# A change to a kernel

A Trainium2 kernel in Tile. Each change is traced through the code before it is run; then its result is given, and at the end why.

## The inputs

From the reference program:

~~~python
D_MODEL = 2048
BATCH = 1
SEQ = 256
DEPTH = 2
N_META = 16
EPS = 1e-6
ATT_HEADS = 8
QK_NOPE = 128
QK_ROPE = 64
V_DIM = 128
Q_LORA = 512
KV_LORA = 256
ROPE_THETA = 10000.0
Q_BLOCK = 128
ATT_WIDTH = ATT_HEADS * V_DIM
SSM_GROUP = 16
SSM_WIDTH = D_MODEL - ATT_WIDTH
SSM_GROUPS = SSM_WIDTH // SSM_GROUP
SSM_STATE = 64
DT_MIN = 1e-3
DT_MAX = 1e-1
MIX_WIDTH = ATT_WIDTH + SSM_WIDTH
IN_COLS = Q_LORA + KV_LORA + QK_ROPE + SSM_WIDTH
D_FF = 5632
N_EXPERTS = 8
TOP_K = 2
D_FF_EXPERT = 1408
N_DENSE = (DEPTH + 1) // 2
N_MOE = DEPTH // 2
kernel_name = "hybrid_mla_s5_moe_encoder"
F32 = jnp.float32
~~~

The reference program's inputs, by name, type and shape:

~~~text
x: float32 [1, 256, 2048]
meta_tokens: float32 [16, 2048]
mix_norm: float32 [2, 2048]
w_in: float32 [2, 2048, 1856]
q_norm: float32 [2, 512]
w_uq: float32 [2, 512, 1536]
kv_norm: float32 [2, 256]
w_ukv: float32 [2, 256, 2048]
ssm_lambda_re: float32 [2, 2, 64, 64]
ssm_lambda_im: float32 [2, 2, 64, 64]
ssm_log_step: float32 [2, 2, 64]
ssm_b_re: float32 [2, 2, 64, 64, 16]
ssm_b_im: float32 [2, 2, 64, 64, 16]
ssm_c_re: float32 [2, 2, 64, 16, 64]
ssm_c_im: float32 [2, 2, 64, 16, 64]
ssm_d: float32 [2, 1024]
ssm_w_glu: float32 [2, 1024, 1024]
attn_out_norm: float32 [2, 1024]
ssm_out_norm: float32 [2, 1024]
w_out: float32 [2, 2048, 2048]
ffn_norm: float32 [2, 2048]
dense_w_gate: float32 [1, 2048, 5632]
dense_w_up: float32 [1, 2048, 5632]
dense_w_down: float32 [1, 5632, 2048]
moe_router: float32 [1, 2048, 8]
moe_w_gate: float32 [1, 8, 2048, 1408]
moe_w_up: float32 [1, 8, 2048, 1408]
moe_w_down: float32 [1, 8, 1408, 2048]
final_norm: float32 [2048]
~~~

## The kernel

This version passes the check below. Parts that the changes do not touch are left out, as marked.

~~~python
import math
from contextlib import ExitStack
import numpy as np
import concourse.bass as bass
import concourse.tile as tile
from concourse import mybir
F32 = mybir.dt.float32
F32R = mybir.dt.float32r
I32 = mybir.dt.int32
AF = mybir.ActivationFunctionType
OP = mybir.AluOpType
AX = mybir.AxisListType
D, L, NMETA = 2048, 272, 16
KD = D // 128
# ... lines 15 to 18 left out
NE, FE, FET = 8, 1408, 11
NG = 64
NC = 68
TC = 4
NQ = NG // 2
# ... lines 24 to 30 stand in the diff
PACEV, PACEW = 12000.0, 12000.0
AHEADF = 1
DEEP = 1
PTV = 2
LEAD = {"prep0": 800.0, "v0": 1200.0, "w0": 1350.0, "scan0": 1200.0,
        "prep1": 400.0, "v1": 800.0, "w1": 700.0, "scan1": 1200.0, "gate": 2125.0}
RAW_BUFS, SPL_BUFS = 5, 3
BLK = 1024
KTS = [(0, 128), (128, 128), (256, 16)]
QSCALE = 192.0 ** -0.5
MLOW, MTOK, MTRI, MIO = 0, 64, 72, 200
# ... lines 42 to 47 left out
GN = {"mix": 0, "ffn": 16, "q": 32, "kv": 36, "att": 38, "ssm": 46}
# ... lines 49 to 54 left out
class Arena:
# ... lines 56 to 58 left out
    def get(self, shape, p=128, top=False):
        w = int(np.prod(shape))
        w2 = (w + 15) // 16 * 16
        gaps, at = [], 0
        for a, b in sorted(self.live) + [(self.n, self.n)]:
            if a - at >= w2:
                gaps.append((at, a))
            at = max(at, b)
        assert gaps, ("arena full", shape, self.n, sorted(self.live))
        at = gaps[-1][1] - w2 if top else gaps[0][0]
        self.live.append((at, at + w2))
        self.peak = max(self.peak, sum(b - a for a, b in self.live))
        v = self.t[:p, at:at + w]
        if len(shape) > 1:
            names = " ".join(f"d{i}" for i in range(len(shape)))
            v = v.rearrange(f"p ({names}) -> p {names}", **{f"d{i}": s for i, s in enumerate(shape)})
        return Held(self, (at, at + w2), v)
    def room(self, *ws):
        live = list(self.live)
        for w in ws:
# ... lines 79 to 86 left out
            live.append((at, at + w))
        return True
class Held:
# ... lines 90 to 93 left out
    def free(self):
        self.arena.live.remove(self.span)
class Top:
    def __init__(self, arena):
        self.a = arena
    def get(self, shape, p=128):
        return self.a.get(shape, p, top=True)
class Ring:
    def __init__(self, arena, n, shape, p=128):
# ... lines 103 to 108 left out
    def free(self):
        for h in self.h:
            h.free()
class Stream:
    def __init__(self, nc, s, blocks, raw, wh, wl):
        self.nc, self.s, self.b, self.wh, self.wl = nc, s, blocks, wh, wl
        self.raw, self.room, self.buf = raw, [(t, len(blocks)) for t in raw], {}
# ... lines 116 to 118 left out
        self.old, self.turn, self.quiet = None, 0, False
    def ring(self, lo, i):
        if i < self.turn:
            r = self.old[lo]
            return r[i % len(r)][:, :self.b[i][1]]
        r = (self.wh, self.wl)[lo]
        return r[(i - self.turn) % len(r)][:, :self.b[i][1]]
    def deeper(self, wh, wl):
        assert self.old is None
        n = self.turn = self.nh
        self.old = self.wh, self.wl
        self.wh, self.wl = ([x] + [r[(n + j) % len(r)] for j in range(len(r))]
                            for x, r in ((wh, self.wh), (wl, self.wl)))
# ... lines 132 to 135 left out
    def place(self):
        while self.nr < self.nd and (self.cur - self.hold > self.nr if self.b[self.nr][2] else self.nl > self.nr):
            self.room.append(self.buf.pop(self.nr))
# ... lines 139 to 147 left out
    def high(self):
        i = self.nh
        if not self.b[i][2]:
            self.nc.scalar.activation(self.ring(0, i), self.src(i), AF.Copy)
        self.nh += 1
    def low(self):
        i = self.nl
        if not self.b[i][2]:
            self.nc.vector.tensor_tensor(self.ring(1, i), self.src(i),
                                         self.ring(0, i).bitcast(F32), op=OP.subtract)
        self.nl += 1
    def start(self):
        for _ in self.raw:
            self.load()
    def tend(self):
        m, n = self.s.m, len(self.b)
        now = self.s.now() + (-1e9 if self.quiet else self.slack)
        if self.nl < self.nh and (self.b[self.nl][2] or m.ready(self.ring(0, self.nl)) <= now + 300):
            self.low()
        if self.nh < min(n, self.nd, self.cur + len(self.wh) - self.hold):
            if self.b[self.nh][2] or (m.clear(self.ring(0, self.nh)) <= now
                                      and m.ready(self.src(self.nh)) <= now):
                self.high()
        while self.nd < n:
            p = self.place()
            if p is None or m.clear(p) > now + 500:
                break
            self.load()
    def take(self, n, hold=0):
        self.hold = hold
        if self.cur < 0 or self.off + n > self.b[self.cur][1]:
            assert self.cur < 0 or self.off == self.b[self.cur][1]
            self.cur += 1
            self.off = 0
            while self.nl <= self.cur:
                while self.nd <= self.cur:
                    self.load()
                if self.nh <= self.cur:
                    self.high()
                self.low()
        self.tend()
        i, a = self.cur, self.off
        self.off += n
        if self.b[i][2]:
# ... lines 192 to 200 stand in the diff
    def where(self, ap):
        tn = ap.tensor
        name = tn.name
        key = (name, ap.offset, tuple(tuple(x) for x in ap.ap))
        if key in self.units:
            return self.units[key]
        if name not in self.mem:
            if isinstance(tn, bass.DRamTensorHandle):
                self.mem[name] = None
            else:
                n = int(np.prod(tn.shape))
# ... lines 212 to 214 left out
        else:
            pat = [tuple(x) for x in ap.ap]
            n, off = self.mem[name][2], ap.offset
            sb = bass.MemoryType.DRAM not in str(ap.space)
            if sb:
                row = n // tn.shape[0]
# ... lines 221 to 229 left out
            for i, (st, c) in enumerate(pat):
                if st == 0 or c == 1:
                    continue
                if i == len(pat) - 1 and st == 1:
                    run = c
                    continue
# ... lines 236 to 239 left out
            if u[-1] - u[0] == len(u) - 1:
                u = slice(int(u[0]), int(u[-1]) + 1)
# ... lines 242 to 253 left out
    def run(self, eng, cost, ins, outs, name=""):
# ... lines 255 to 259 left out
        for ap in outs:
            n, u = self.where(ap)
            if u is not None:
                w, r, _ = self.mem[n]
                t = max(t, r[u].max())
                if eng != "PE":
                    t = max(t, w[u].max())
        if eng == "PE" and t:
# ... lines 268 to 284 left out
    def dma(self, q, out, *ins):
# ... lines 286 to 289 left out
        t = max(t, self.t["DGE"]) if q != "pool" else t
        e = t + (500.0 if q != "pool" else 600.0)
        self.q[q] = e
        if q != "pool":
            self.t["DGE"] = e
        d = max(self.t["DMA"], e + 650.0) + size_all(out) / 90.0
        self.t["DMA"] = d
        self.mark("DMA", d, ins, [out])
        if self.log is not None:
            self.log.append(("DMA", d - size_all(out) / 90.0, d, "dma"))
        return d + 960.0
def size_all(ap):
    n = 1
    for x in ap.shape:
        n *= x
    return n
def size(ap):
    n = 1
    for x in ap.shape[1:]:
        n *= x
    return n
class Eng:
    def __init__(self, eng, model, tag, cost):
        self.eng, self.m, self.tag, self.cost = eng, model, tag, cost
    def __getattr__(self, name):
        f = getattr(self.eng, name)
        if name == "dma_start":
            def d(out, in_):
                f(out, in_)
                return self.m.dma(self.tag, out, in_)
            return d
        if name == "indirect_dma_start":
            def x(**k):
                f(**k)
                self.m.dma(self.tag, k["out"], k["in_"], k["in_offset"].ap)
            return x
        if self.cost is None:
            return f
        def g(*a, **k):
            ops = [x for x in a if isinstance(x, bass.AP)]
            ins = ops[1:] + [x for n, x in k.items() if isinstance(x, bass.AP) and n != "accum_out"]
            outs = ops[:1] + ([k["accum_out"]] if "accum_out" in k else [])
            self.m.run(self.tag, self.cost(name, ops, k), ins, outs, name)
            return f(*a, **k)
        return g
def psum(ap):
    return bass.MemoryType.PSUM in str(ap.space)
def pe_cost(name, a, k):
    n = size(a[0])
# ... lines 339 to 342 left out
    return 2 * max(107.0, n / 1.2 + 2)
def dve_cost(name, a, k):
    n = size(a[0]) if name != "tensor_reduce" else size(a[1])
    f = 65.0 + (63.0 if any(psum(x) for x in a) else 0.0)
# ... lines 347 to 352 stand in the diff
        m = sched.m
        self.vector = Eng(nc.vector, m, "DVE", dve_cost)
        self.scalar = Eng(nc.scalar, m, "ACT", act_cost)
# ... lines 356 to 361 stand in the diff
    def __init__(self):
        self.m = Model()
        self.side = []
        self.lead = dict(LEAD)
        self.idle = 0
# ... lines 367 to 372 stand in the diff
            return w()
        return self.now() >= w
    def now(self):
        return self.m.t["PE"]
    def add(self, gen, urgent=None):
        self.side.append([gen, None, urgent])
# ... lines 379 to 385 left out
    def run(self, gen=None):
        main = [gen, None] if gen is not None else None
        while True:
# ... lines 389 to 396 left out
            for t in list(self.side):
                if t[2] and not t[2]():
                    continue
                while self.ready(t[1]):
# ... lines 401 to 412 left out
            if not did:
                self.m.t["PE"] += 100.0
# ... lines 415 to 418 left out
    def where(self, tasks):
        out = []
        for g, w in tasks:
            while getattr(g, "gi_yieldfrom", None) is not None:
                g = g.gi_yieldfrom
            out.append((g.__name__, g.gi_frame.f_lineno if g.gi_frame else None, w))
        return out
    def soon(self, margin=600.0):
        return max(self.m.t["DVE"], self.m.t["ACT"]) + margin
class Kern:
    def __init__(self, ctx, tc, A, out, dbg=None):
# ... lines 430 to 432 left out
        self.pp = ctx.enter_context(tc.tile_pool(name="persist", bufs=1))
        ps = ctx.enter_context(tc.tile_pool(name="psum", bufs=1, space=bass.MemoryType.PSUM))
# ... lines 435 to 439 left out
        self.escr = [dp.tile([NG, 16, 112], F32, name=f"escr{l}") for l in range(2)]
# ... lines 441 to 443 left out
        self.xtok = dp.tile([256, D], F32, name="xtok")
        self.h = self.pp.tile([128, KD, L], F32, name="h")
# ... lines 446 to 449 left out
        self.XH = self.pp.tile([128, KD, L], F32R, name="XH")
        self.XL = self.pp.tile([128, KD, L], F32R, name="XL")
        self.Wt = self.pp.tile([128, 1280], F32, name="Wp")
        self.Wp = self.Wt[:, :2 * (TC + 2) * NG].rearrange("p (r s g) -> p r s g", r=2, s=TC + 2)
        self.L8 = self.pp.tile([128, 2, 2, NG], F32, name="L8")
# ... lines 455 to 457 left out
        raw = [self.pp.tile([128, BLK], F32, name=f"raw{i}") for i in range(RAW_BUFS)]
        wh = [self.pp.tile([128, BLK], F32R, name=f"wh{i}") for i in range(SPL_BUFS)]
        wl = [self.pp.tile([128, BLK], F32R, name=f"wl{i}") for i in range(SPL_BUFS)]
        self.S = Stream(nc, self.s, self.blocks(), raw, wh, wl)
        self.pend = []
        self.nsq = self.nsum = 0
        self.acc = None
# ... lines 465 to 477 left out
    def grab(self):
        yield lambda: len(self.avail) > 0
        if self.patient:
            yield lambda: len(self.avail) > 0 and self.s.m.clear(self.avail[0]) <= self.s.now() + 200
        return self.avail.pop(0)
    def drop(self, bank):
        self.avail.append(bank)
# ... lines 485 to 492 left out
        return Arena(p.tile([128, n], dtype, name="fa" if dtype == F32 else "ra"), n)
    def arenas(self, ctx, f32, f32r):
        return self.arena(ctx, f32, F32), self.arena(ctx, f32r, F32R)
    def blocks(self):
# ... lines 497 to 503 stand in the diff
        def add(ap):
            for i in range(ap.shape[0]):
                out.append((ap[i], ap.shape[2], False))
        add(A["w_moe_g"][0, 8:16])
# ... lines 508 to 515 left out
    def rdy(self, *aps):
        return self.s.m.ready(*aps) + 200.0
# ... lines 518 to 525 left out
    def gemm(self, ps, kt, xh, xl, wait=None):
        nc = self.nc
        for k in range(kt):
            if wait:
                yield wait(k)
            self.flush_ready()
            if xl is None:
                nc.tensor.matmul(ps, self.S.take(128), xh(k), start=(k == 0), stop=(k == kt - 1))
                yield None
                continue
            wh, wl = self.S.take(128)
            nc.tensor.matmul(ps, wh, xh(k), start=(k == 0), stop=False)
            nc.tensor.matmul(ps, wh, xl(k), start=False, stop=False)
            nc.tensor.matmul(ps, wl, xh(k), start=False, stop=(k == kt - 1))
            yield None
    def sq_acc(self, ps, src, width, k, kt, acc=None):
        n = src.shape[-1]
        self.nsq += 1
        while self.pend and self.nsq - self.nsum > 2:
            self.pend.pop(0)[0]()
        if acc is not None:
            acc = acc[:, :n]
            if k == 0:
                self.flush()
        s = acc if acc is not None and k == 0 else self.sq.next()[:, :n]
        self.nc.scalar.activation(s, src, AF.Square, scale=float(width ** -0.5))
        def add():
            self.nsum += 1
            self.nc.tensor.matmul(ps[:, :n], self.ones, s, start=(k == 0), stop=(k == kt - 1))
        def total():
            self.nsum += 1
            self.nc.tensor.matmul(ps[:, :n], self.ones, acc, start=True, stop=True)
# ... lines 558 to 564 stand in the diff
        self.later(add if acc is None else join, s)
    def later(self, f, *aps):
        self.pend.append((f, aps))
    def flush(self, n=0):
        while len(self.pend) > n:
            self.pend.pop(0)[0]()
    def flush_ready(self):
        while self.pend and self.rdy(*self.pend[0][1]) <= self.s.now():
            self.pend.pop(0)[0]()
    def rstd(self, ps, n, dst):
        self.flush()
        self.nc.scalar.activation(dst, ps[:, :n], AF.Sqrt, bias=self.eps[:, 0:1])
        self.nc.vector.reciprocal(dst, dst)
    def summed(self):
        while self.nsum < self.nsq:
            want = self.nsq
            def done():
                self.flush_ready()
                return self.nsum >= want
# ... lines 584 to 591 left out
    def hilo(self, hi, lo, src, g, now=False):
        self.nc.scalar.activation(hi, src, AF.Copy, scale=g)
        def low():
            self.nc.vector.scalar_tensor_tensor(lo, src, g, hi.bitcast(F32), op0=OP.mult, op1=OP.subtract)
        if now:
            low()
        else:
            self.later(low, hi)
    def gain(self, l, name, k):
        c = l * GNL + GN[name] + k
        return self.gn[:, c:c + 1]
    def feed_on(self, l, name, ks, c0, ps):
        for k in ks:
            src = self.h[:, k, c0:]
            hi, lo = self.XH[:, k, c0:], self.XL[:, k, c0:]
            g = self.gain(l, name, k)
            yield lambda: self.nsq - self.nsum < 3
            self.nc.scalar.activation(hi, src, AF.Copy, scale=g)
            self.sq_acc(ps, src, D, k, KD, self.acc)
            yield self.s.m.ready(hi)
            self.nc.vector.scalar_tensor_tensor(lo, src, g, hi.bitcast(F32), op0=OP.mult, op1=OP.subtract)
            self.fed = k + 1
    def feed(self, l, name, k, c0, ps):
        src = self.h[:, k, c0:]
        self.hilo(self.XH[:, k, c0:], self.XL[:, k, c0:], src, self.gain(l, name, k))
# ... lines 617 to 622 stand in the diff
        nc.vector.memset(self.eps[:, 0:1], EPS)
        nc.vector.memset(self.eps[:, 1:2], math.pi / 2)
        nc.gpsimd.memset(self.Wt, 0.0)
        nc.scalar.dma_start(self.gn, A["gn"])
        nc.scalar.activation(self.tmp.next()[:, :1], self.eps[:, 0:1], AF.Sin)
        for a, b, n in ((0, 2, 1), (2, 4, 0), (4, 8, 1), (8, 12, 1), (12, 16, 2)):
            nc.scalar.dma_start(self.h[:, a:b], A["hT"][:, a:b])
            for _ in range(n):
                self.S.load()
    def exp_(self, l, F, x, shape, need_m1):
        nc = self.nc
        n, r, a, p = (F.get(shape, 64) for _ in range(4))
# ... lines 635 to 637 left out
        nc.vector.tensor_scalar(n.ap, n.ap, mag, None, op0=OP.subtract)
# ... lines 639 to 646 left out
        e = F.get(shape, 64)
        nc.vector.scalar_tensor_tensor(e.ap, a.ap, 1.0, p.ap, op0=OP.add, op1=OP.mult)
        m = None
        if need_m1:
            m = F.get(shape, 64)
            nc.vector.tensor_tensor(m.ap, a.ap, p.ap, op=OP.mult)
            nc.vector.scalar_tensor_tensor(m.ap, p.ap, -1.0, m.ap, op0=OP.add, op1=OP.add)
        for t in (n, r, a, p):
            t.free()
        return e, m
    def prep(self, l, F):
        nc, A = self.nc, self.A
        TT, V = nc.vector.tensor_tensor, nc.vector
        F = Top(F)
# ... lines 661 to 665 left out
        dt, _ = yield from self.exp_(l, F, par[:, 256:258], [2], False)
# ... lines 667 to 671 left out
        TT(v2(a.ap), v2(lre), dtb, op=OP.mult)
        TT(v2(th.ap), v2(lim), dtb, op=OP.mult)
# ... lines 674 to 677 left out
        V.tensor_scalar(k.ap, k.ap, mag, None, op0=OP.subtract)
# ... lines 679 to 689 left out
        nc.scalar.activation(sh.ap, th.ap, AF.Sin, scale=0.5)
        nc.scalar.activation(cs.ap, k.ap, AF.Sin, scale=-1.0, bias=self.eps[:64, 1:2])
        yield f"prep{l}"
        P = F.get([2, TC + 1, 2, 128], 64)
# ... lines 694 to 696 left out
        TT(t1.ap, em1.ap, cs.ap, op=OP.mult)
        TT(t2.ap, sh.ap, sh.ap, op=OP.mult)
        V.scalar_tensor_tensor(dr.ap, t2.ap, -2.0, t1.ap, op0=OP.mult, op1=OP.add)
        TT(li, e.ap, sn.ap, op=OP.mult)
# ... lines 701 to 704 left out
        TT(t1.ap, lre, lre, op=OP.mult)
        TT(t2.ap, lim, lim, op=OP.mult)
        TT(den.ap, t1.ap, t2.ap, op=OP.add)
# ... lines 708 to 710 left out
        TT(t1.ap, dr.ap, lre, op=OP.mult)
        TT(t2.ap, li, lim, op=OP.mult)
        TT(t1.ap, t1.ap, t2.ap, op=OP.add)
        TT(br.ap, t1.ap, den.ap, op=OP.mult)
        TT(t1.ap, li, lre, op=OP.mult)
        TT(t2.ap, dr.ap, lim, op=OP.mult)
        TT(t1.ap, t1.ap, t2.ap, op=OP.subtract)
        TT(bi.ap, t1.ap, den.ap, op=OP.mult)
# ... lines 719 to 806 left out
        TT = self.nc.vector.tensor_tensor
        yield self.rdy(pb, bt)
        yield f"v{l}"
        TT(v, pb, bt, op=OP.mult)
# ... lines 811 to 836 left out
        st = self.st
# ... lines 838 to 843 left out
        st = self.st
# ... lines 845 to 856 left out
    def ssm_x(self, l, F):
        nc, st = self.nc, self.st
# ... lines 859 to 870 left out
        for qb in range(4):
# ... lines 872 to 874 left out
            for q in range(0, 8, VG):
# ... lines 876 to 878 left out
                for i in range(VG):
# ... lines 880 to 888 left out
                    nc.scalar.activation(X[0:64, :, :, g::NQ].rearrange("p s r h -> p r h s"),
                                         ps[0:64, :, :, 0:NC - 1], AF.Copy)
                    nc.scalar.activation(X[64:128, ::-1, :, g::NQ].rearrange("p s r h -> p r h s"),
                                         ps[64:128, :, :, 1:NC], AF.Copy)
# ... lines 893 to 895 left out
    def ssm_scan(self, l, F):
        nc, st = self.nc, self.st
        TT = nc.vector.tensor_tensor
# ... lines 899 to 901 left out
        t1, t2 = F.get([2, NG], top=True), F.get([2, NG], top=True)
# ... lines 903 to 908 left out
        t1.free()
        t2.free()
        st["tX"] = self.rdy(X.ap)
        self.flags.add(("scan", l))
    def ssm_h(self, l, F):
        nc, st = self.nc, self.st
# ... lines 915 to 922 left out
        for T in TORD:
            for a in (0, 4):
# ... lines 925 to 928 left out
                nc.scalar.activation(t[0:64, :, :, 1:NC],
                                     X[0:64, :, :, g:g + 4].rearrange("p s r g -> p g r s"), AF.Copy)
                nc.vector.tensor_copy(t[64:128, :, :, 0:NC - 1],
                                      X[64:128, ::-1, :, g:g + 4].rearrange("p s r g -> p g r s"))
                st["hq"].append((t, self.rdy(t)))
# ... lines 934 to 940 stand in the diff
        ns = (2 * 2 * G * S * 16, 2 * 256, 2 * G * 128, 2 * G * S * 16, G * S * 16, NG, G * 16)
        n = sum((x + 15) // 16 * 16 for x in ns)
        yield lambda: F.room(n)
        own = F.get([n], top=True)
# ... lines 945 to 948 left out
        d2, Dd = f.get([NG], 16), f.get([G, 16], 16)
# ... lines 950 to 952 left out
        def load(g0, n, ring, name):
            t = ring.next()
            w = t.shape[2] * t.shape[3]
# ... lines 956 to 962 left out
        def toep(b, w):
# ... lines 964 to 974 left out
            nc.scalar.activation(e, ps, AF.Copy)
            self.drop(bank)
            yield self.rdy(e)
            g0 = first(b)
# ... lines 979 to 987 stand in the diff
                                  e[0:16, :, 0:TC].rearrange("p g s c -> p g (s c)"))
                nc.sync.dma_start(rows(self.escr[l], off, [[112, 16], [16 * 112, G], [1, x]]),
                                  e[32:48, :, 2:S - 1].rearrange("p g s c -> p g (s c)"))
                kept["e"] += 1
# ... lines 992 to 994 left out
        def spread(T):
            hf, qb = divmod(T, 4)
            for j in range(TC):
                nc.sync.dma_start(rows(self.mscr[l], (qb * 128 + 64 * hf + j) * 512, [[TC * 512, 16], [64, 8], [1, 64]]),
# ... lines 999 to 1001 left out
        for b in range(NB):
            if pace:
                yield self.s.now() + pace
# ... lines 1005 to 1009 left out
            w = rw.next()
            yield self.s.m.clear(w)
            def p(r):
                return (self.Wp[:, r, :, g0:g0 + G].rearrange("p s (g o) -> p s g o", o=1)
# ... lines 1014 to 1030 stand in the diff
                dst = self.wscr[l][T].rearrange("p (a r m) -> p a r m", a=8 // G, r=2)
                nc.sync.dma_start(dst[:, g0 % 8 // G], w[:, :, 1:TC + 1].rearrange("p r s g c -> p r (s g c)"))
                kept["w"] += 1
                if (g0 + G) % 8 == 0:
                    self.tW[l].add(T)
# ... lines 1036 to 1040 left out
            if (b + 1) * G % 8 == 0 and (b + 1) * G // 8 + 1 < NG // 8:
# ... lines 1042 to 1046 left out
        own.free()
    def ssm_w(self, l, F):
        st = self.st
# ... lines 1050 to 1053 left out
        rw, rm = Ring(F, 3, [8 // GW[l], 2, TC, GW[l], 16]), Ring(F, 2, [8, 16 * TC])
# ... lines 1055 to 1067 left out
    def ssm_y(self, l, F):
        nc, st = self.nc, self.st
        q0 = NMETA if l else 0
        N, k0 = L - q0, q0 // TC
        yield self.has("scan", l)
        yield lambda: "rh" in st and self.R is not None and F.room(8 * N, 512, 512) and self.R.room(8 * N, 8 * N)
        R = self.R
        g_ = st["g"] = F.get([8, N], top=True)
        gh, gl = st["gh"], st["gl"] = R.get([8, N]), R.get([8, N])
        ry = Ring(F, 2, [TC, 8, 16], NC)
        idn = self.cst[:NC, CI:CI + NC]
        def turn(T, y, t):
            yield t
            bank = yield from self.grab()
            ps = bank[:, :L].rearrange("p (t k) -> p t k", t=TC)
            for j in range(TC):
                nc.tensor.transpose(ps[:, j], y[:, j].rearrange("p g c -> p (g c)"), idn)
            nc.scalar.activation(g_[:, T].rearrange("p (k t) -> p t k", t=TC), ps[:, :, k0:], AF.Gelu_apprx_tanh)
            self.drop(bank)
            nc.scalar.activation(gh[:, T], g_[:, T], AF.Copy)
            yield self.rdy(gh[:, T])
            nc.vector.tensor_tensor(gl[:, T], g_[:, T], gh[:, T].bitcast(F32), op=OP.subtract)
            st["nT"] += 1
        st["nT"] = 0
        for i, T in enumerate(TORD):
# ... lines 1093 to 1098 left out
            ps = bank[:NC].rearrange("p (g t c) -> p g t c", g=8, t=TC)
# ... lines 1100 to 1117 left out
        for r in (ry, st["rh"], st["U"], st["X"]) + st["rw"]:
            r.free()
        self.flags.add(("Y", l))
    def ahead(self, l, F):
        yield from self.prep(l, F)
        def put_v(b, v):
            n = VG * 256
            a = b * n % 1024
            def put():
                self.nc.sync.dma_start(self.vscr[b * n // 1024][:, a:a + n], v.rearrange("p g r m -> p (g r m)"))
                kept.append(b)
            self.post(put, v)
        kept = []
        def pace(b):
            return self.s.now() + PACEV * VG / 4, lambda: len(kept) >= b
# ... lines 1133 to 1138 left out
        ps = bank[:, :n]
# ... lines 1140 to 1145 left out
    def latent(self, l, ps, n, src, hi, lo, name, kt, r):
# ... lines 1147 to 1153 left out
        if hi is None:
            for m in range(kt):
                V.scalar_tensor_tensor(src[:, m], src[:, m], self.gain(l, name, m), r, op0=OP.mult, op1=OP.mult)
# ... lines 1157 to 1161 left out
        for m in range(kt):
            self.nc.scalar.activation(hi[:, m, :n], src[:, m], AF.Copy, scale=self.gain(l, name, m))
        for m in range(kt):
            yield self.rdy(hi[:, m, :n])
            V.scalar_tensor_tensor(lo[:, m, :n], src[:, m], self.gain(l, name, m), hi[:, m, :n].bitcast(F32),
                                   op0=OP.mult, op1=OP.subtract)
        self.st["t" + name] = self.rdy(lo[:, :, :n])
        self.flags.add((name, l))
    def mixer(self, l, F, R, swap=None):
        nc = self.nc
        TT = nc.vector.tensor_tensor
        q0 = NMETA if l else 0
        N = L - q0
        XH, XL = self.XH, self.XL
        raw = l == 0
        E = R if raw else F
        self.R = None if raw else R
        st = self.st = {"sc": 0, "nu": 0}
        add = self.s.add
        add(self.attention(l, F, N, q0))
        add(self.ssm_x(l, F), (lambda: st["sc"] >= XHEAD) if l else None)
        add(self.ssm_scan(l, F))
        add(self.ssm_h(l, F))
        add(self.ssm_y(l, F))
        add(self.ssm_w(l, F))
        add(self.ssm_v1(l, F) if l else self.ssm_v0(l, F))
# ... lines 1188 to 1205 stand in the diff
            self.flags.add(("u", l, T))
        rin_r = r_in.ap.rearrange("p (k j) -> p j k", j=TC)[:, ::-1]
        pre = []
# ... lines 1209 to 1228 stand in the diff
            TT(ue, ps.rearrange("p (k j) -> p j k", j=TC)[:, ::-1], rin_r, op=OP.mult)
            self.post(lambda: put_u(T, ue), ue)
        for i, T in enumerate(TORD):
            yield from u_tile(i, T)
        if raw:
            cqh, cql, ckh, ckl = cqf, None, ckf, None
# ... lines 1235 to 1239 left out
        cq, ck = pair(cqh, cql), pair(ckh, ckl, slice(0, L))
        def ap(t):
            return None if t is None or raw else t.ap
        nq = self.psum("n")
        for m in range(4):
            ps = self.psum("m")[:, :N]
            yield from self.gemm(ps, KD, *xq)
# ... lines 1247 to 1253 stand in the diff
        for m in range(2):
            ps = self.psum("m")[:, :L]
# ... lines 1256 to 1272 stand in the diff
        vv, v3 = E.get([2, 1024]), E.get([2, 128])
        nq = 2 if raw else 1 + DEEP
        rqn, rkn = Ring(F, nq, [N]), Ring(F, nq, [L])
        st["kpe"], st["qr"], st["vv"], st["v3"] = kpe, qr, vv, v3
        st["rings"] = Ring(E, 6 if raw else 2 + 2 * DEEP, [L]), Ring(F, 2, [3, N]), Ring(E, 8, [4])
# ... lines 1278 to 1284 left out
        for m in range(4):
            ps = self.psum("m")[:, :N]
            yield from self.gemm(ps, 4, *cq)
            yield lambda: m < 2 or m - 2 in st["rope"]
            t = rqr.next()
            nc.scalar.activation(t, ps, AF.Copy)
            add(self.rope(qr[:, m], t, q0, N, lambda m=m: roped(m)))
        yield st["tkv"]
        w = [self.S.take(1024, k) for k in range(2)]
        for i, (a, n) in enumerate(KTS):
            for c in range(2):
                ps = self.psum("m")
                for k in range(2):
                    if raw:
# ... lines 1299 to 1301 left out
                        continue
                    wh, wl = w[k][0][:, c * 512:c * 512 + 512], w[k][1][:, c * 512:c * 512 + 512]
                    nc.tensor.matmul(ps, ckh[:, k, a:a + 128], wh, start=(k == 0), stop=False)
                    nc.tensor.matmul(ps, ckl[:, k, a:a + 128], wh, start=False, stop=False)
                    nc.tensor.matmul(ps, ckh[:, k, a:a + 128], wl, start=False, stop=(k == 1))
                    yield None
                if i < 2:
                    nc.scalar.activation(vv[:, i, c * 512:c * 512 + 512], ps, AF.Copy)
                    continue
                for j in range(4):
                    nc.scalar.activation(v3[32 * j:32 * j + n, c], ps[:n, j * 128:j * 128 + 128], AF.Copy)
        for h in range(HEADS):
            yield lambda: h - st["sc"] < nq
            q, k = rqn.next(), rkn.next()
            ps = self.psum("m")[:, :N]
            yield from self.gemm(ps, 4, *cq)
            nc.scalar.activation(q, ps, AF.Copy)
            ps = self.psum("m")[:, :L]
            yield from self.gemm(ps, 2, *ck)
            nc.scalar.activation(k, ps, AF.Copy)
            st["qk"][h] = q, k, self.rdy(q, k)
        yield self.has("att", l)
        for t in (cqh, ckh) + (() if raw else (cql, ckl)) + (kr, kpe, qr, vv, v3, rqn, rkn, rqr):
            t.free()
# ... lines 1326 to 1329 left out
        yield from self.w_out(l, 0, q0, ra.ap, None, ("ra", l))
        ra.free()
        yield self.has("Y", l)
        self.dump("ath", XH[:, :8])
        self.dump("atl", XL[:, :8])
# ... lines 1335 to 1341 stand in the diff
            t = self.tmp.next()[:, :N]
            nc.scalar.activation(t, ps, AF.Sigmoid)
# ... lines 1344 to 1350 stand in the diff
        yield from self.w_all(0, F, GW[0], 0)
    def mixer_end(self, l, F):
        q0 = NMETA if l else 0
        rs = F.get([L - q0])
        self.s.add(self.norm(self.ns, L - q0, rs.ap, ("rs", l)))
        self.nps = self.psum("n")
        yield from self.w_out(l, 1, q0, rs.ap, self.nps, ("rs", l))
        rs.free()
    def w_out(self, l, half, q0, r, nps, flag):
        nc = self.nc
        XH, XL = self.XH, self.XL
        N = L - q0
        for m in range(KD):
            self.S.quiet = half and l and m == KD - 1
            ps = self.psum("m")[:, :N]
            yield from self.gemm(ps, 8, lambda k: XH[:, 8 * half + k, q0:], lambda k: XL[:, 8 * half + k, q0:])
# ... lines 1367 to 1369 left out
            hm = self.h[:, m, q0:]
            nc.vector.tensor_tensor(hm, hm, t, op=OP.add)
            if half and l:
                self.route_feed(m, nps)
            elif half and m < 8:
                self.feed(l, "ffn", m, q0, nps)
        if half and not l:
            self.fed = 8
            self.s.add(self.feed_on(l, "ffn", range(8, KD), q0, nps))
    def attention(self, l, F, N, q0):
        nc, st = self.nc, self.st
# ... lines 1381 to 1389 left out
        def scores(h):
# ... lines 1391 to 1394 left out
            for a, m in qts:
# ... lines 1396 to 1403 left out
                nc.scalar.activation(p, ps, AF.Exp, scale=QSCALE, bias=c[:, 1:2], accum_out=c[:, 2:3])
# ... lines 1405 to 1408 left out
        def tail(h, a, p, c):
# ... lines 1410 to 1412 left out
            nc.scalar.activation(p, p, AF.Copy, scale=c[:, 3:4])
            P[h, a] = p
        def turn(h):
# ... lines 1416 to 1461 left out
    def dense(self, F, R):
        nc = self.nc
        TT = nc.vector.tensor_tensor
        XH, XL, h = self.XH, self.XL, self.h
# ... lines 1466 to 1512 left out
        self.acc = None
# ... lines 1514 to 1534 left out
    def route_feed(self, m, nps):
# ... lines 1536 to 1541 left out
        nc.scalar.activation(s, src, AF.Square, scale=float(D ** -0.5))
# ... lines 1543 to 1546 left out
        def turn():
# ... lines 1548 to 1555 left out
        def add():
            self.nsum += 1
            for i in range(2):
                nc.tensor.matmul(nps[:, i:i + 1], s[:, i * 128:(i + 1) * 128], self.ones[:, 0:1],
                                 start=(m == 0 and i == 0), stop=(m == KD - 1), skip_group_check=True)
        self.later(turn, src)
        self.later(add, s)
    def turned(self, m):
        nc, z = self.nc, self.z
        if m % 2:
# ... lines 1566 to 1572 left out
            def scale():
# ... lines 1574 to 1580 left out
    def route(self, F):
        nc, z = self.nc, self.z
        V, TT = nc.vector, nc.vector.tensor_tensor
# ... lines 1584 to 1591 left out
        low = k[:, MLOW:MLOW + 64].rearrange("p (i e f) -> p i e f", i=1, e=8).to_broadcast([128, 2, 8, 8])
        TT(t, a, b, op=OP.is_equal)
        TT(f, a, b, op=OP.is_gt)
        TT(t, t, low, op=OP.mult)
        TT(t, t, f, op=OP.add)
# ... lines 1597 to 1600 left out
        ps = self.psum("m")
# ... lines 1602 to 1608 left out
        V, TT = nc.vector, nc.vector.tensor_tensor
# ... lines 1610 to 1627 left out
        TT(f.ap, f.ap, rc.ap, op=OP.mult)
# ... lines 1629 to 1643 left out
        TT(t.ap, t.ap, lg.ap, op=OP.add)
# ... lines 1645 to 1652 left out
    def onehot(self, e, base):
        z = self.z
        io, rk = z["k"][:, MIO:MIO + 128], z["rank2" if base else "rank"]
# ... lines 1656 to 1667 left out
        ps = yield from self.grab()
# ... lines 1669 to 1680 left out
        ps = yield from self.grab()
# ... lines 1682 to 1694 left out
        self.nc.vector.tensor_tensor(lo, ps, hi.bitcast(F32), op=OP.subtract)
# ... lines 1696 to 1700 left out
        for _ in range(3):
# ... lines 1702 to 1743 left out
    def gate_up(self, S, e, c):
# ... lines 1745 to 1748 left out
        for n, kk in enumerate(HALVES if c + e == 0 else range(KD)):
# ... lines 1750 to 1753 left out
            for ps in (pg, pu):
                wh, wl = S.take(w)
# ... lines 1756 to 1766 left out
        nc.scalar.activation(sg, pg, AF.Silu, scale=z["sc"][:, e, 0:1])
# ... lines 1768 to 1772 left out
        def turn():
# ... lines 1774 to 1788 left out
    def down(self, S, e):
# ... lines 1790 to 1793 left out
        for q in range(4):
            ps = self.psum("s")
            for f in range(FET):
                wh, wl = S.take(512)
# ... lines 1798 to 1825 left out
    def experts(self, S, F, base, then=None):
# ... lines 1827 to 1848 left out
        nc, tc, z, S = self.nc, self.tc, self.z, self.S
# ... lines 1850 to 1862 left out
        S.slack, S.quiet = SLACK, False
# ... lines 1864 to 1883 left out
    def all(self, stop=None):
# ... lines 1885 to 1899 left out
        with ExitStack() as c1:
            F, R = self.arenas(c1, FA_DENSE, RA_DENSE)
# ... lines 1902 to 1909 left out
        with ExitStack() as c1:
            F, R = self.arenas(c1, FA_MIX, RA_MIX)
            run(self.mixer(1, F, R))
            run()
        with ExitStack() as c1:
            F, R = self.arenas(c1, FA_MOE, RA_MOE)
            c3 = c1.enter_context(ExitStack())
            T = self.arena(c3, RH_MOE, F32)
# ... lines 1918 to 2051 left out
~~~

## The check

Each version is built for the chip and then run in the instruction-level simulator with its race detector on. The run must end, and the outputs must be finite and agree with the reference within bounds. A version can fail by a data race, a semaphore race, a deadlock, NaN or inf, wrong values, a read of memory that it has not written, or a refusal by the build. The simulator fills memory that was never written with NaN and refuses most reads of bytes that still belong to an earlier tile. Tile gives a tile its slot at its first write; tiles of one tag take their slots in the order in which the code first writes them, while other ready work may be reordered; a deadlock over slots is found when the kernel is built.

## Change 1, to the kernel above

~~~diff
--- before.py
+++ after.py
@@ -24,7 +24,7 @@
 VG = 2
 TORD = (0, 4, 1, 5, 2, 6, 3, 7)
 SLACK = 6000.0
-NRAW = 40
+RAW = list(range(6)) + list(range(30, 40))
 VQ = 3
 GW = (2, 4)
 XHEAD = 0
@@ -192,9 +192,9 @@
             return self.src(i)[:, a:a + n]
         return self.ring(0, i)[:, a:a + n], self.ring(1, i)[:, a:a + n]
 class Model:
-    OUT = {"PE": 197.0, "DVE": 127.0, "ACT": 152.0, "DMA": 960.0}
+    OUT = {"PE": 197.0, "DVE": 127.0, "ACT": 152.0, "POOL": 200.0, "DMA": 960.0}
     def __init__(self):
-        self.t = {"PE": 0.0, "DVE": 0.0, "ACT": 0.0, "DGE": 0.0, "DMA": 0.0}
+        self.t = {"PE": 0.0, "DVE": 0.0, "ACT": 0.0, "POOL": 0.0, "DGE": 0.0, "DMA": 0.0}
         self.q = {}
         self.mem, self.units = {}, {}
         self.log = None
@@ -347,6 +347,8 @@
     return f + n * {"reciprocal": 6.4, "memset": 0.3, "tensor_scalar": 0.6}.get(name, 1.05)
 def act_cost(name, a, k):
     return (52.0 if psum(a[1]) else 93.0) + (93.0 if "accum_out" in k else 0.0) + 0.84 * size(a[0])
+def pool_cost(name, a, k):
+    return 250.0 + 2.2 * size(a[0])
 class Proxy:
     def __init__(self, nc, sched):
         self._nc = nc
@@ -356,6 +358,7 @@
         self.tensor = Eng(nc.tensor, m, "PE", pe_cost)
         self.sync = Eng(nc.sync, m, "SP", None)
         self.gpsimd = Eng(nc.gpsimd, m, "pool", None)
+        self.pool = Eng(nc.gpsimd, m, "POOL", pool_cost)
     def __getattr__(self, name):
         return getattr(self._nc, name)
 class Sched:
@@ -367,6 +370,8 @@
     def ready(self, w):
         if w is None:
             return True
+        if w == "pool":
+            return self.m.t["POOL"] < self.now() + 1500.0
         if isinstance(w, str):
             return self.m.t["DVE"] < self.now() + self.lead[w]
         if callable(w):
@@ -497,7 +502,7 @@
         out = []
         for n in ("w_mix0", "w_dense", "w_mix1"):
             ap = self.A[n]
-            out += [(ap[i], ap.shape[2], n == "w_mix0" and i < NRAW) for i in range(ap.shape[0])]
+            out += [(ap[i], ap.shape[2], n == "w_mix0" and i in RAW) for i in range(ap.shape[0])]
         return out + self.moe_blocks()
     def moe_blocks(self):
         out, A = [], self.A
@@ -558,7 +563,7 @@
         def join():
             self.nsum += 1
             if k:
-                self.nc.vector.tensor_tensor(acc, acc, s, op=OP.add)
+                self.joiner.tensor_tensor(acc, acc, s, op=OP.add)
             if k == kt - 1:
                 self.nsq += 1
                 self.later(total, acc)
@@ -617,6 +622,7 @@
         self.sq_acc(ps, src, D, k, KD, self.acc)
     def start(self):
         nc, A = self.nc, self.A
+        self.joiner = nc.vector
         self.eye = self.cst[:, CE:CE + 16]
         nc.gpsimd.dma_start(self.cst, A["cst"])
         nc.vector.memset(self.ones, 1.0)
@@ -934,7 +940,9 @@
                 n += 1
     def w_all(self, l, F, G, pace):
         nc, A = self.nc, self.A
-        TT = nc.vector.tensor_tensor
+        TT = (nc.vector if l else nc.pool).tensor_tensor
+        VT = nc.vector.tensor_tensor
+        turn = "w1" if l else "pool"
         NB = NG // G
         S = TC + 2
         yield self.has("prep", l)
@@ -979,9 +987,9 @@
             dd = d2[:, g0:g0 + G].rearrange("p (g o) -> p g o", o=1).to_broadcast([16, G, 16])
             ey = self.eye[0:16].rearrange("p (o c) -> p o c", o=1).to_broadcast([16, G, 16])
             q = Dd.ap
-            TT(e[0:16, :, 0], e[0:16, :, 0], e[32:48, :, S - 1], op=OP.add)
-            TT(q, dd, ey, op=OP.mult)
-            TT(e[0:16, :, 0], e[0:16, :, 0], q, op=OP.add)
+            VT(e[0:16, :, 0], e[0:16, :, 0], e[32:48, :, S - 1], op=OP.add)
+            VT(q, dd, ey, op=OP.mult)
+            VT(e[0:16, :, 0], e[0:16, :, 0], q, op=OP.add)
             def store():
                 off, x = g0 * 16 * 112, 16 * (TC - 1)
                 nc.sync.dma_start(rows(self.escr[l], off + x, [[112, 16], [16 * 112, G], [1, 16 * TC]]),
@@ -1014,17 +1022,17 @@
                         .to_broadcast(sh))
             def cc(r):
                 return c[:, :, r, :].rearrange("p (o g) c -> p o g c", o=1).to_broadcast(sh)
-            yield f"w{l}"
+            yield turn
             TT(w[:, 0], p(0), cc(0), op=OP.mult)
-            yield f"w{l}"
+            yield turn
             TT(t.ap, p(1), cc(1), op=OP.mult)
-            yield f"w{l}"
+            yield turn
             TT(w[:, 0], w[:, 0], t.ap, op=OP.subtract)
-            yield f"w{l}"
+            yield turn
             TT(w[:, 1], p(0), cc(1), op=OP.mult)
-            yield f"w{l}"
+            yield turn
             TT(t.ap, p(1), cc(0), op=OP.mult)
-            yield f"w{l}"
+            yield turn
             nc.vector.scalar_tensor_tensor(w[:, 1], w[:, 1], -1.0, t.ap, op0=OP.mult, op1=OP.subtract)
             def put(g0=g0, w=w):
                 T = g0 // 8
@@ -1188,18 +1196,15 @@
         if l == 0:
             add(self.w0(F))
         st["accs"] = None if raw else [F.get([L]) for _ in range(2)]
+        wacc = self.Wt[:, 2 * (TC + 2) * NG:][:, :L]
         cqf, ckf = F.get([4, N]), F.get([2, L])
-        st["acc"] = acc = None if raw else st["accs"][0].ap
+        st["acc"] = None if raw else st["accs"][0].ap
         r_in = F.get([L])
         st["X"], st["U"] = self.xu if raw else self.room_xu(F)
         rue = Ring(F, 2, [TC, NC])
         def pair(h, l, *s):
             return lambda k: h[(slice(None), k) + s], None if l is None else lambda k: l[(slice(None), k) + s]
-        if raw:
-            X0 = E.get([KD, L])
-            x, xq = pair(X0, None), pair(X0, None)
-        else:
-            x, xq = pair(XH, XL), pair(XH, XL, slice(q0, L))
+        x, xq = pair(XH, XL), pair(XH, XL, slice(q0, L))
         def put_u(T, ue):
             nc.gpsimd.dma_start(self.uscr[l][T], ue.rearrange("p j k -> p (j k)"))
             st["nu"] += 1
@@ -1209,20 +1214,41 @@
         if l == 0:
             self.nps = self.psum("n")
             pre = [self.psum("m")[:, :L] for _ in range(2)]
+            X0 = E.get([KD, L])
+            low = []
+            def parts():
+                yield lambda: self.nsum >= KD
+                for k in range(KD):
+                    nc.scalar.activation(XH[:, k], X0[:, k], AF.Copy)
+                    yield self.rdy(XH[:, k])
+                    yield "pool"
+                    nc.pool.tensor_tensor(XL[:, k], X0[:, k], XH[:, k].bitcast(F32), op=OP.subtract)
+                    low.append(k)
+            add(parts())
+            self.joiner = nc.pool
             for k in range(KD):
                 nc.scalar.activation(X0[:, k], self.h[:, k], AF.Copy, scale=self.gain(0, "mix", k))
-                self.sq_acc(self.nps, self.h[:, k], D, k, KD)
+                self.sq_acc(self.nps, self.h[:, k], D, k, KD, wacc)
                 self.flush_ready()
                 for ps in pre:
                     nc.tensor.matmul(ps, self.S.take(128), X0[:, k], start=(k == 0), stop=(k == KD - 1))
                 yield None
+            while self.pend and self.pend[0][0].__name__ != "total":
+                self.flush(len(self.pend) - 1)
+            self.joiner = nc.vector
         add(self.norm(self.nps, L, r_in.ap, ("r_in", l)))
         def u_tile(i, T):
             if pre:
                 ps = pre.pop(0)
             else:
                 ps = self.psum("m")[:, :L]
-                yield from self.gemm(ps, KD, *x)
+                if raw and i == 2:
+                    yield from self.gemm(ps, KD, *pair(X0, None))
+                    yield lambda: len(low) == KD
+                    X0.free()
+                    st["accs"] = [E.get([L]) for _ in range(2)]
+                else:
+                    yield from self.gemm(ps, KD, *x)
             yield self.has("r_in", l)
             yield lambda: st["nu"] >= i - 1
             ue = rue.next()
@@ -1247,7 +1273,7 @@
             if m == 0:
                 rue.free()
             TT(cqf[:, m], ps, r_in[:, q0:], op=OP.mult)
-            self.sq_acc(nq, cqf[:, m], 512, m, 4, acc)
+            self.sq_acc(nq, cqf[:, m], 512, m, 4, st["accs"][0].ap)
         rq, rk = F.get([N]), F.get([L])
         add(self.latent(l, nq, N, cqf.ap, ap(cqh), ap(cql), "q", 4, rq.ap))
         nk = self.psum("n")
@@ -1256,17 +1282,15 @@
             yield from self.gemm(ps, KD, *x)
             TT(ckf[:, m], ps, r_in.ap, op=OP.mult)
             yield self.has("root", "q", l)
-            self.sq_acc(nk, ckf[:, m], 256, m, 2, None if raw else st["accs"][1].ap)
+            self.sq_acc(nk, ckf[:, m], 256, m, 2, st["accs"][1].ap)
         add(self.latent(l, nk, L, ckf.ap, ap(ckh), ap(ckl), "kv", 2, rk.ap))
         ps = self.psum("m")[:, :L]
         yield from self.gemm(ps, KD, *x)
-        if raw:
-            X0.free()
         kr = E.get([L], top=True)
         TT(kr.ap, ps, r_in.ap, op=OP.mult)
         yield self.has("q", l)
         yield self.has("kv", l)
-        for t in (rq, rk, r_in) + (() if raw else (cqf, ckf)):
+        for t in (rq, rk, r_in) + (tuple(st["accs"]) if raw else (cqf, ckf)):
             t.free()
         yield lambda: F.room(0 if raw else 2304, 4 * N, *[3 * N] * 2, *[L] * (7 if raw else 7 + 4 * DEEP), *[16] * (0 if raw else 8))
         kpe, qr = F.get([L]), F.get([4, N])
@@ -1335,7 +1359,7 @@
         self.dump("g", st["g"].ap)
         g, gh, gl = st["g"], st["gh"], st["gl"]
         ns = self.ns = self.psum("n")
-        acc = None if raw else self.Wt[:, BLK:]
+        acc = wacc if raw else self.Wt[:, BLK:]
         for m in range(8):
             ps = self.psum("m")[:, :N]
             yield from self.gemm(ps, 8, lambda k: gh[:, k], lambda k: gl[:, k])
@@ -1344,7 +1368,7 @@
             TT(t, t, g[:, m], op=OP.mult)
             self.hilo(XH[:, 8 + m, q0:], XL[:, 8 + m, q0:], t, self.gain(l, "ssm", m))
             self.sq_acc(ns, t, 1024, m, 8, acc)
-        for t in [g, gh, gl] + (st["accs"] or []):
+        for t in [g, gh, gl] + ([] if raw else st["accs"]):
             t.free()
     def w0(self, F):
         yield self.has("V0", 0)
~~~

### Trace

1. Hunks in order.
 - `NRAW = 40` becomes `RAW`, blocks 0..5 and 30..39 of `w_mix0`.
 - `Model` gains a POOL clock and OUT entry.
 - `pool_cost`, `nc.pool`, and a `"pool"` wait in `Sched.ready` are new.
 - `blocks()` tests `i in RAW`.
 - `join` uses `self.joiner`, set in `start`.
 - `w_all` moves its `TT` to GpSimd for layer 0; three ops on `e` and `Dd` stay on VectorE as `VT`.
 - `mixer`: `wacc` in the tail of `Wt`; `x`, `xq` always on `XH`/`XL`; `X0` is short-lived; `parts` splits it.
 - `accs` for layer 0 come from `E`, used for `nq` and `nk`, then freed.
 - The gate sum uses `wacc` in layer 0.

2. Raw blocks against consumption. Does each `take` get the form its caller unpacks? A block is 1024 columns. The `pre` loop takes 2 x 128 for 16 values of k, 4096 columns, so blocks 0..3, one AP each. Tile `i == 2` runs `gemm` with `xl` None, 2048 columns, blocks 4 and 5. Tiles 3..7 are 5 x 2 blocks, 6..15, unpacked as `wh, wl`. The four `cq` tiles are 16..23, the two `ck` tiles 24..27, the `kr` tile 28 and 29. The rope tiles take 4 x 4 x 128 = 2048, blocks 30 and 31. The two `take(1024, k)` are 32 and 33. Eight heads take 8 x 6 x 128 = 6144, blocks 34..39. Raw use is exactly 0..5 and 30..39, and the total of 40 agrees with the old constant.

3. Can `Stream` handle raw, split, raw? `high` and `low` skip the write for a raw block and still advance `nh`, `nl`. At block 6, `ring(0, 6)` is slot 0 of 3; the bound `nh < cur + 3 - hold` keeps a slot until its block is passed. `place` retires each block by its own flag: `cur - hold > nr` for raw, `nl > nr` for split. Both conditions are per block, so mixed order is covered by the printed lines; the load body is left out.

4. `wacc` bounds. 2 * 6 * 64 = 768, and `Wt` is 1280 wide, so `wacc` is columns 768..1039. `Wp` covers 0..767; no overlap. In layer 1 the gate uses 1024..1279, 256 wide = N. First writer of `wacc` as accumulator: at k = 0 `s = acc`, and ScalarE writes all 272 columns; the join for k = 0 adds nothing. Joins 1..15 add. Nothing stale is read.

5. Is the join sequence complete? Entry k = 0 flushes, then pending joins drain when `nsq - nsum > 2`. At k = 15 the join raises `nsq` to 17 and queues `total`. After the loop, `while self.pend and self.pend[0][0].__name__ != "total"` pops from the front. With one pending join, `flush(0)` pops it, it appends `total`, and `flush` pops that also; the list is empty and the loop ends. With more pending, it pops until `total` heads the list or none is left. Either way every join runs while `joiner` is GpSimd, and `nsum` is at least 16. `total` writes `nps[:, :272]` in one start-and-stop matmul, so no accumulation group stays open.

6. Is a GpSimd operand illegal? The Trainium skill's PSUM page says GpSimd cannot touch PSUM. The join takes `wacc` and the `sq` ring, filled by ScalarE and read by the PE as moving operand, so SBUF. `parts` takes `X0`, `XH`, `XL`, all SBUF. The `TT` calls shown in `w_all` take `w`, `t`, `Wp` and `c`, with `w` and `t` from arenas. The op adding `e[0:16]` and `e[32:48]`, on differing partitions, stays on VectorE. The final `scalar_tensor_tensor` stays on VectorE too. Most of lines 945 to 974 and 1036 to 1046 is left out; no printed `TT` of `w_all` has a PSUM operand.

7. Do successive GpSimd ops race between cores? The Trainium skill's GPSIMD page warns that a Pool op reading partitions that another core wrote in the preceding op can see stale bytes. Each op here reads the same partitions it writes, so each core reads its own. Tile also tracks RAW and WAR across engines and places the semaphores, and nothing here is raw synchronisation.

8. `XH`/`XL` before first read. Tile 3 is the first `gemm` on them. Before it, tile 2 does `yield lambda: len(low) == KD`, and `low` grows only after both halves of chunk k are issued, k = 0, middle 7, last 15. `parts` starts at `nsum >= KD`, which step 5 reaches, and which is after all sixteen writes of `X0`. Every read follows its write in program order.

9. Could the Python scheduler stall there? `ready("pool")` asks POOL time below PE time plus 1500. A join costs 250 + 2.2 * 272 = 848, a finite clock; when nothing runs `m.t["PE"] += 100.0` closes the gap. `parts` is a side task with no `urgent` test, so it advances while the main generator waits. `w_all` shares the test and makes the same progress. No circular wait.

10. `X0.free()`. Remaining readers? The `pre` matmuls, tile 2 and `parts` are all issued. `accs` then take 544 columns of the same arena; writes over old `X0` bytes are ordered by access history, since the arena is one tile. `X0` spanned 4352, so `accs` and then `kr` at the top fit.

11. Type of `accs` in layer 0. `matmul(ps, self.ones, acc)` would mix types if `E` were F32R. `X0` from `E` is multiplied with raw F32 weights, and `parts` reads it without `.bitcast(F32)`, unlike `XH`. So `E` is F32 in layer 0, as `wacc` is.

12. Lifetimes and names. `accs` are set at tile 2, before `nq` and `nk`. They are freed after `has("q")` and `has("kv")`, so both totals are out; the gate loop frees `[]` for layer 0, no double free. Removed `acc` is reassigned before its next printed use at the gate. `X0` and `low` exist only where `raw` holds. `self.joiner` is set in `start`.

13. Does the gate reuse `wacc` too early? Its k = 0 calls `flush` before overwriting, and the first norm's `r_in` was consumed long before. Numerically, three products of high and low parts replace a float32 product, the form layer 1 already uses.

14. Forecast: no fault follows from the printed lines. The riskiest new access is the read of `XL` by tile 3, closed by `yield lambda: len(low) == KD`. Residual risk lies in the omitted `w_all` and arena lines.

Verdict before the run: it passes the check (chance of passing: 83 in 100).

### Result

The version passed the check. It also gave the right result on a Trainium2 chip.

## Why change 1 passed

A near version read memory that it had not written, or went out of bounds:

~~~text
RuntimeError: Attempt to read data for sbuf tensor XL_91 (id: 12) accessed memory that's uninitialized
~~~

From that version to this one (the hunks that bear on the fault; 6 others are left out):

~~~diff
--- before.py
+++ after.py
@@ -25,5 +25,5 @@
 TORD = (0, 4, 1, 5, 2, 6, 3, 7)
 SLACK = 6000.0
-RAW = (30, 40)
+RAW = list(range(6)) + list(range(30, 40))
 VQ = 3
 GW = (2, 4)
@@ -1214,18 +1215,26 @@
             self.nps = self.psum("n")
             pre = [self.psum("m")[:, :L] for _ in range(2)]
-            for k in range(KD + 1):
-                if k < KD:
-                    self.feed(0, "mix", k, 0, self.nps)
-                if k == 0:
-                    continue
-                self.flush(2)
+            X0 = E.get([KD, L])
+            low = []
+            def parts():
+                yield lambda: self.nsum >= KD
+                for k in range(KD):
+                    nc.scalar.activation(XH[:, k], X0[:, k], AF.Copy)
+                    yield self.rdy(XH[:, k])
+                    yield "pool"
+                    nc.pool.tensor_tensor(XL[:, k], X0[:, k], XH[:, k].bitcast(F32), op=OP.subtract)
+                    low.append(k)
+            add(parts())
+            self.joiner = nc.pool
+            for k in range(KD):
+                nc.scalar.activation(X0[:, k], self.h[:, k], AF.Copy, scale=self.gain(0, "mix", k))
+                self.sq_acc(self.nps, self.h[:, k], D, k, KD, wacc)
+                self.flush_ready()
                 for ps in pre:
-                    wh, wl = self.S.take(128)
-                    nc.tensor.matmul(ps, wh, XH[:, k - 1], start=(k == 1), stop=False)
-                    nc.tensor.matmul(ps, wh, XL[:, k - 1], start=False, stop=False)
-                    nc.tensor.matmul(ps, wl, XH[:, k - 1], start=False, stop=(k == KD))
+                    nc.tensor.matmul(ps, self.S.take(128), X0[:, k], start=(k == 0), stop=(k == KD - 1))
                 yield None
-            while self.pend[0][0].__name__ != "add":
+            while self.pend and self.pend[0][0].__name__ != "total":
                 self.flush(len(self.pend) - 1)
+            self.joiner = nc.vector
         add(self.norm(self.nps, L, r_in.ap, ("r_in", l)))
         def u_tile(i, T):
@@ -1234,5 +1243,11 @@
             else:
                 ps = self.psum("m")[:, :L]
-                yield from self.gemm(ps, KD, *x)
+                if raw and i == 2:
+                    yield from self.gemm(ps, KD, *pair(X0, None))
+                    yield lambda: len(low) == KD
+                    X0.free()
+                    st["accs"] = [E.get([L]) for _ in range(2)]
+                else:
+                    yield from self.gemm(ps, KD, *x)
             yield self.has("r_in", l)
             yield lambda: st["nu"] >= i - 1
~~~

The easiest place to break is the first read of `XL`. `parts` fills it on a side task, chunk by chunk. Tiles 0 and 1 read `X0[:, k]`, which `nc.scalar.activation(X0[:, k], ...)` writes just before, and tile 2 reads `X0` as well. Tile 3 is the first to read `XL`, after `yield lambda: len(low) == KD`; `low` grows only once the write of `XL[:, k]` has been issued. Tile orders the engines from there. This rule is from the code.

The near version read `XL[:, k - 1]` inside the preload loop, while `feed` queued each low part through `later(low, hi)`. After the feed of k, the queue ends with `low` of k and `add` of k, so `flush(2)` issues the low part of k - 1. At k = 16 there is no feed, so `flush(2)` keeps the last two entries, the `low` and `add` of 15. The matmuls then read `XL[:, 15]` unwritten, unless a side task flushed it during the preceding yield. The message names `XL` as uninitialized, not the chunk; chunk 15 is the likely one.

The trace in hindsight. The forecast was right. Step 8 decided it: every read of `XL` follows sixteen issued writes, and the near run shows what happens when one is missing. The recounts hold: raw blocks 0 to 5 and 30 to 39, `wacc` at columns 768 to 1039, a join at 848. Steps 3, 6, 9 and 12 rest partly on left-out lines of the stream, `w_all`, the scheduler and `latent`. Step 11 infers the arena's type from its use. The pass settles these for this version: no stall, no type refusal, no lost block.

To carry over. When a low part is produced by a deferred queue or a side task, count at the last trip which entries a partial flush leaves behind. Check that a guard on issued writes stands before the first matmul that reads it.
